# A change to a kernel

A Trainium2 kernel in Tile for eight cores. Each change is traced through the code before it is run; then its result is given, and at the end why.

## The inputs

From the reference program:

~~~python
D_MODEL = 1024
BATCH = 1
SEQ = 1024
DEPTH = 2
CTX_LEN = 256
GRID_W = 64
ROPE_BASE = 10000.0
Q_BLOCK = 128
EPS = 1e-6
D_MIX = D_MODEL
SSD_WIDTH = D_MIX // 2
SSD_HEAD_DIM = 64
SSD_HEADS = SSD_WIDTH // SSD_HEAD_DIM
SSD_GROUPS = 2
SSD_STATE = 128
SSD_CHUNK = 128
CONV_K = 5
XBC_DIM = SSD_WIDTH + 2 * SSD_GROUPS * SSD_STATE
GQA_WIDTH = D_MIX // 4
GQA_HEAD_DIM = 64
GQA_HEADS = GQA_WIDTH // GQA_HEAD_DIM
GQA_KV_HEADS = GQA_HEADS // 2
DIFF_WIDTH = D_MIX // 4
DIFF_V_DIM = 64
DIFF_HEADS = DIFF_WIDTH // DIFF_V_DIM
DIFF_QK_DIM = DIFF_V_DIM // 2
IN_SPLITS = (
    ("xbc", XBC_DIM), ("z", SSD_WIDTH), ("dt", 2 * SSD_HEADS),
    ("gq", GQA_HEADS * GQA_HEAD_DIM), ("gk", GQA_KV_HEADS * GQA_HEAD_DIM),
    ("gv", GQA_KV_HEADS * GQA_HEAD_DIM), ("gg", GQA_WIDTH),
    ("dq", 2 * DIFF_HEADS * DIFF_QK_DIM), ("dk", 2 * DIFF_HEADS * DIFF_QK_DIM),
    ("dv", DIFF_HEADS * DIFF_V_DIM), ("dg", DIFF_WIDTH),
)
IN_COLS = sum(s for _, s in IN_SPLITS)
~~~

The reference program's inputs, by name, type and shape, before any split over the cores:

~~~text
x: bfloat16 [1, 1024, 1024]
c: bfloat16 [1, 1024]
ctx: bfloat16 [1, 256, 1024]
c_ctx: bfloat16 [1024]
w_mod: bfloat16 [2, 1024, 3072]
b_mod: bfloat16 [2, 3072]
g_pre: bfloat16 [2, 1024]
g_post: bfloat16 [2, 1024]
w_in: bfloat16 [2, 1024, 3344]
conv_w: bfloat16 [2, 5, 1024]
conv_b: bfloat16 [2, 1024]
a_log_fwd: bfloat16 [2, 8]
a_log_bwd: bfloat16 [2, 8]
dt_bias_fwd: bfloat16 [2, 8]
dt_bias_bwd: bfloat16 [2, 8]
d_skip: bfloat16 [2, 8]
ssd_norm_g: bfloat16 [2, 512]
q_norm_g: bfloat16 [2, 64]
k_norm_g: bfloat16 [2, 64]
diff_lambda: bfloat16 [2, 4, 32]
diff_norm_g: bfloat16 [2, 64]
w_out: bfloat16 [2, 1024, 1024]
~~~

## The kernel

This version passes the check below. Parts that the changes do not touch are left out, as marked.

~~~python
# ... lines 1 to 3 stand in the diff
F32 = mybir.dt.float32
F16 = mybir.dt.float16
BF = mybir.dt.bfloat16
AF = mybir.ActivationFunctionType
OP = mybir.AluOpType
# ... lines 9 to 14 stand in the diff
        "x": (None, m, None),
        "ctx": (None, m, None),
        "w_mod": (None, None, m),
        "b_mod": (None, m),
    }
def _consts():
    i = np.arange(128)
    t, j = i % 32, i // 32
    le = (i[:, None] <= i[None, :]).astype(np.float32)
# ... lines 24 to 29 left out
    c16 = np.concatenate(
        [np.eye(128, dtype=np.float32), le, ge, gt, lt, np.ones((128, 128), np.float32), le * s, ge * s,
         le * blk, ge * blk, gt * blk, lt * blk, le * blk * s, ge * blk * s, bm4], 1).astype(np.float16)
    c32 = np.concatenate([np.eye(128, dtype=np.float32), (t[:, None] == t[None, :]).astype(np.float32), bm4], 1).astype(np.float32)
    n = np.arange(1024)
    rows, cols = n // 64, n % 64
    def ang(dim):
        q = dim // 4
        inv = (10000.0 ** (-np.arange(q, dtype=np.float32) / q)).astype(np.float32)
        return np.concatenate([rows[:, None] * inv, cols[:, None] * inv], 1).astype(np.float32)
    ag, ad = ang(64), ang(32)
# ... lines 41 to 106 stand in the diff
        stackA = cp.tile([122, 128], BF, name="stackA")
        early_loads()
        late_loads()
        def gate(t, dep):
            P.tensor_copy(t, dep)
        def load_w(l, gates, first=False):
            w = {}
            def ld(name, width, pieces, deps):
                t = cp.tile([128, 8 * width + min(width, 512)], BF, tag=name, name=name)
                tv = t[:, 0:8 * width].rearrange("p (k n) -> p k n", k=8)
                if name == "wzg":
                    w["wz"] = (t, tv, width)
                    w["wg"] = (t[:, 512:], tv[:, :, 512:], width)
# ... lines 120 to 137 stand in the diff
        def load_wo(l, dep):
# ... lines 139 to 145 stand in the diff
        id16 = cc(0)
        LE, GE, GT, LT, ONE, LES, GES = (cc(i) for i in range(1, 8))
        LEC, GEC, GTC, LTC, LECS, GECS = (cc(i) for i in range(8, 14))
        BM4 = cc(14, 4)
        id32, J4 = c32[:, 0:128], c32[:, 128:256]
        mhalf = cp.tile([128, 8], F32, name="mhalf")
        P.memset(mhalf[:], -0.5)
# ... lines 153 to 158 left out
        ps = psum()
# ... lines 160 to 171 left out
        def modulate(l):
            ps = psum()
            for t in range(3):
                for k in range(8):
                    T.matmul(ps[:, 4 * t:4 * t + 4], lhsT=wmt[:, l, k, 128 * t:128 * t + 128], rhs=s4[:, k, :], start=(k == 0), stop=(k == 7))
            m1 = sb([128, 3, 4], F32, "m1")
            V.tensor_copy(m1[:], ps[:, 0:12].rearrange("p (t f) -> p t f", f=4))
            ms = sb([128, 3, 2], F32, "modsend%d" % l)
            V.tensor_tensor(ms[:], m1[:, :, 0:2], m1[:, :, 2:4], OP.add)
            V.tensor_tensor(ms[:], ms[:], colB[:, 32 + 3 * l:35 + 3 * l].unsqueeze(2).to_broadcast([128, 3, 2]), OP.add)
# ... lines 182 to 191 stand in the diff
            A = cp.tile([128, 2, 8], F32, name="A%d" % l)
            B = cp.tile([128, 2, 8], F32, name="B%d" % l)
            mv = modall[l].rearrange("p m v -> p v m")
            gp = colB[:, 16 + 8 * l:24 + 8 * l].unsqueeze(1).to_broadcast([128, 2, 8])
            V.scalar_tensor_tensor(A[:], mv[:, :, 8:16], 1.0, gp, OP.add, OP.mult)
            V.tensor_copy(B[:], mv[:, :, 0:8])
            Am.append(A)
            Bm.append(B)
# ... lines 200 to 205 left out
        d0 = ms0[0:1, 0, 0:1]
# ... lines 207 to 212 left out
        gdram = [dp.tile([16, 128], F32, name="gdram%d" % l) for l in range(2)]
        Gc = cp.tile([128, 256], F32, name="Gc")
        Gl = []
        def load_G(l):
            mv = modall[l].rearrange("p m v -> p v m")
            gq = colA[:, 104 + 8 * l:112 + 8 * l].unsqueeze(1).to_broadcast([128, 2, 8])
            V.tensor_tensor(g32[:, l], mv[:, :, 16:24], gq, OP.mult)
            ps = psum()
# ... lines 221 to 234 stand in the diff
        vcs = cp.tile([128, 2, 65], F16, name="vcs")
        qaug = cp.tile([128, 5, 128], F16, name="qaug")
# ... lines 237 to 239 left out
        edges = cp.tile([128, 10, 64], F16, name="edges")
        vctx = cp.tile([128, 2, 6, 65], F16, name="vctx")
        V.memset(edges[:, 0:1, :], 0.0)
        V.memset(edges[:, 9:10, :], 0.0)
# ... lines 244 to 284 left out
        def build_diag(l):
            diag = cp.tile([128, 40, 128], BF, tag="diag", name="diag")
            cwb = cp.tile([128, 40], BF, tag="cwb", name="cwb")
            P.tensor_copy(cwb[:], colA[:, 40 * l:40 * l + 40])
            for a in range(0, 40, 20):
                P.affine_select(diag[:, a:a + 20, :], cwb[:, a:a + 20].unsqueeze(2).to_broadcast([128, 20, 128]), pattern=[[0, 20], [-1, 128]], compare_op=OP.is_equal, fill=0.0, base=0, channel_multiplier=1)
            return diag
        def norm1(l):
            junk = sb([128, 1024], F32, "big1")
            ss = sb([128, 2], F32, "ss")
            rs = sb([128, 2], F32, "rs")
# ... lines 296 to 312 left out
        def norm2(l, psu):
            u32 = sb([128, 8, 160], F32, "u32")
            uhi = sb([128, 8, 160], F16, "uhi")
            ulo = sb([128, 8, 160], F16, "ulo")
            for hf in range(2):
                for k in range(4):
                    kk = 4 * hf + k
# ... lines 320 to 328 left out
            for hf in range(2):
                for k in range(4):
                    kk = 4 * hf + k
# ... lines 332 to 336 left out
        for l in range(2):
            last = l == 1
# ... lines 339 to 341 left out
            u32, uhi, ulo = norm2(l, psu)
            def proj(ps, off, wn, c0, n, lo):
                tv = w[wn][1]
# ... lines 345 to 348 left out
            def projc(ps, off, wn, offs, n, lo):
                t, _, width = w[wn]
# ... lines 351 to 364 left out
            xbcT = sb([128, 8, 168], F16, "xbcT")
            for t0 in range(0, 8, 3):
                nt = min(3, 8 - t0)
                ps = pbig()
                for t in range(nt):
                    for k in range(8):
                        T.matmul(ps[:, 160 * t:160 * t + 160], lhsT=w["wx"][1][:, k, 128 * (t0 + t):128 * (t0 + t) + 128], rhs=uhi[:, k, :], start=(k == 0), stop=(k == 7))
                pv = ps[:, 0:160 * nt].rearrange("p (t n) -> p t n", n=160)
                S.activation(xbcT[:, t0:t0 + nt, 2:130], pv[:, :, 0:128], AF.Copy)
                V.tensor_copy(xbcT[:, t0:t0 + nt, 134:166], pv[:, :, 128:160])
                if t0 < 6:
                    P.tensor_tensor(ulo[:, 4 * (t0 // 3):4 * (t0 // 3) + 4], u32[:, 4 * (t0 // 3):4 * (t0 // 3) + 4], uhi[:, 4 * (t0 // 3):4 * (t0 // 3) + 4], OP.subtract)
# ... lines 377 to 386 stand in the diff
                diag = build_diag(0)
            psdt = psum()
            proj(psdt, 0, "wdt", 0, 16, False)
            t, _, width = w["wdt"]
# ... lines 391 to 414 left out
            def do_rope(E, src, n, d, tab, tg, out=None):
# ... lines 416 to 420 left out
                s0 = rope[:, tab + d:tab + d + hd].unsqueeze(1).to_broadcast([128, n, hd])
# ... lines 422 to 460 left out
            S.activation(ks2[:, :, 0:128], ps[:, 0:512].rearrange("p (s t) -> p s t", t=128), AF.Copy)
            V.tensor_copy(ks2[:, :, 128:160], ps[:, 512:640].rearrange("p (a b) -> p a b", b=32))
            ps = psum(F16)
            proj(psq, 256, "wqd", 0, 256, True)
            for i in range(3):
                T.transpose(ps[:, 128 * i:128 * i + 128], kaug[:, i, :], id16)
            S.activation(ks1[:, :, 0:128], ps[:, 0:256].rearrange("p (s t) -> p s t", t=128), AF.Copy)
            V.tensor_copy(ks1[:, :, 128:160], ps[:, 256:384].rearrange("p (a b) -> p a b", b=64)[:, :, 0:32])
            kr1 = cp.tile([128, 8, 2, 160], F16, tag="kr1", name="kr1")
# ... lines 470 to 481 stand in the diff
            V.tensor_tensor(dA[:, 0:16], dt[:, 0:16], nega[:, l], OP.mult)
            V.tensor_tensor(dA[:, 16:20], dt[:, 16:20], negac[:, l], OP.mult)
            dAx = sb([128, 4, 4], F16, "dAx")
            V.tensor_tensor(dAx[:], dA[:, 16:20].unsqueeze(1).to_broadcast([128, 4, 4]), BM4.unsqueeze(2).to_broadcast([128, 4, 4]), OP.mult)
            pse = psum()
            sp = [(0, GT, dA[:, 0:8]), (8, LT, dA[:, 8:16]), (16, LE, dA[:, 0:8]), (24, GE, dA[:, 8:16]), (32, ONE, dA[:, 0:16]),
                  (48, GTC, dA[:, 16:18]), (50, LTC, dA[:, 18:20]), (52, LEC, dA[:, 16:18]), (54, GEC, dA[:, 18:20]), (56, ONE, dAx[:].rearrange("p a b -> p (a b)"))]
            for o, m, r in sp:
                n = r.shape[1]
# ... lines 491 to 531 left out
            qn = normB(q3(psq[:, 0:256], 64), 4, r6q, rbc[:, 64 * l:64 * l + 64].unsqueeze(1).to_broadcast([128, 4, 64]), "q", V)
# ... lines 533 to 536 left out
            if not last:
                augq(P, qaug[:, 4:5], qnc[:, 0:1], 64)
                augq(P, daq[:, 8:10], qcv[:, 0:2], 32)
            daqv = daq[:].rearrange("p (t a) b -> p t (a b)", a=2)
# ... lines 541 to 557 stand in the diff
                S.activation(t_[:, 0:n], src, AF.Tanh, scale=0.5)
                V.scalar_tensor_tensor(out, t_[:, 0:n], 1.0, src, OP.add, OP.mult)
            def qtrans(dst, src, a, n):
                ps = psum(F16)
                for i in range(n):
                    T.transpose(ps[:, 128 * i:128 * i + 128], src(i), id16)
# ... lines 564 to 568 left out
            mx = sb([128, 12, 3], F32, "mx%d" % l)
            kcx = cp.tile([128, 6, 256], F16, tag="wv", name="kcx")
            def klat(ks):
                return kr1[:, :, ks, 0:128] if ks < 2 else kr2[:, :, ks - 2, 0:128]
# ... lines 573 to 577 left out
            def passA(*gr):
# ... lines 579 to 585 stand in the diff
                        else:
                            T.matmul(ps[:, 0:256], lhsT=qTA[rw, qs, :], rhs=kcx[rw, ks, :], start=True, stop=True)
                            V.tensor_reduce(mx[:, i, 2:3], ps[:, 0:256], AX.X, OP.max)
            osb = sb([128, 12, 65], F32, "osb")
# ... lines 590 to 596 stand in the diff
                    for i in gr:
# ... lines 598 to 622 left out
            snd = cp.tile([128, 8, 260], F32, tag="diag", name="snd1")
            uc = sb([128, 8, 164], F16, "uc")
            def conv(t0):
                nt = min(3, 8 - t0)
                ps = pbig()
                for t in range(nt):
                    row = 80 + 8 * l + t0 + t
# ... lines 630 to 633 left out
                tt = sb([128, 3, 164], F32, "convt")
                S.activation(tt[:, 0:nt], pv, AF.Tanh, scale=0.5)
                V.scalar_tensor_tensor(uc[:, t0:t0 + nt], tt[:, 0:nt], 1.0, pv, OP.add, OP.mult)
            ev = edges[:].rearrange("p r (t e) -> p r t e", e=8)
            left = ev[:, bass.ds(pid_v, 1)].rearrange("p a t e -> p (a t) e")
# ... lines 639 to 739 left out
            for d in range(2):
                xs = sb([128, 8, 64], F16, "xs%d" % d)
                V.tensor_tensor(xs[:], x3, dds[:, 8 * d:8 * d + 8].unsqueeze(2).to_broadcast([128, 8, 64]), OP.mult)
# ... lines 743 to 745 left out
                S.activation(snd[:, :, 64 * d:64 * d + 64], ps[:].rearrange("p (h d) -> p h d", d=64), AF.Copy)
            for d in range(2):
                ps = psum()
# ... lines 749 to 758 stand in the diff
            hist = cp.tile([128, 8, 256], F32, tag="wqd", name="hist")
            def hs(i, kd):
                return hist[:, i, 64 * kd:64 * kd + 64]
            def rc(i, kd):
                return rcv[:, i, 64 * kd:64 * kd + 64]
            def step(dst, src, i, kd):
                V.scalar_tensor_tensor(dst, src, rcv[:, i, 256 + kd:257 + kd], rc(i, kd), OP.mult, OP.add)
            def scan():
                step(hs(2, 2), rc(0, 2), 1, 2)
# ... lines 768 to 782 left out
            wo = load_wo(l, mx[0:1, 3, 0:1])
# ... lines 784 to 796 left out
            if not last:
                mxc = sb([128, 3], F32, "mxc")
# ... lines 799 to 805 stand in the diff
                    V.tensor_reduce(mxc[:, kd:kd + 1], ps[:, 0:256], AX.X, OP.max)
                V.tensor_scalar(qaug[:, 4, 64:65], mxc[:, 0:1], -1.0, None, OP.mult)
                V.tensor_scalar(daq[:, 8:10, 32], mxc[:, 1:3], -1.0, None, OP.mult)
            scan()
# ... lines 810 to 823 stand in the diff
                coef(1)
# ... lines 825 to 828 left out
            if not last:
# ... lines 830 to 836 stand in the diff
                    for t in range(2):
# ... lines 838 to 840 left out
                    S.activation(ptc[:, kd], ps[:, 0:256].rearrange("p (a b) -> p a b", a=2), AF.Exp, scale=(0.125 if kd == 0 else 32.0 ** -0.5))
# ... lines 842 to 855 left out
            ysb = sb([128, 512], F32, "ysb")
# ... lines 857 to 877 left out
                s4_ = sb([128, 4], F32, "ds" + tg)
# ... lines 879 to 885 left out
            def ssd_a(y, nh, off, eo, gate, cross, tg):
                for d in range(2):
                    t_ = sb([128, nh, 64], F32, "yo" + tg)
# ... lines 889 to 912 left out
            if not last:
# ... lines 914 to 918 left out
                for d in range(2):
                    for j in range(4):
                        T.matmul(ps[32 * j:32 * j + 32, 128 * d:128 * d + 128].rearrange("p (h d) -> p h d", d=64), lhsT=uc[:, 6 + j // 2, 132:164], rhs=r2[:, 2 * j:2 * j + 2, 128 + 64 * d:192 + 64 * d], start=True, stop=True, tile_position=(0, 32 * j))
                r1c = ssd_a(yscb[:], 2, [ps[:, 0:128], ps[:, 128:256]], 16, gcz[:, 0:128], True, "c")
# ... lines 923 to 929 stand in the diff
                        T.matmul(pso[n][:], lhsT=yT[:, c, 0:128], rhs=wo[:, c, 512 * n:512 * n + 512], start=(c == 0), stop=(c == 7))
            V.tensor_scalar(ytok[:, 0:4, :].rearrange("p a b -> p (a b)"), ysb[:], r1[:], None, OP.mult)
# ... lines 932 to 935 left out
            V.tensor_tensor(yT[:, 0:4, 0:128], pv[:, 0:4], sgc.unsqueeze(2).to_broadcast([128, 4, 128]), OP.mult)
# ... lines 937 to 945 left out
            jk = sb([128, 1024], F32, "big1")
# ... lines 947 to 952 left out
            td = sb([128, 1024], F32, "big2")
            if last:
                hallt = cp.tile([128, 8704], BF, tag="wx", name="hallt")
            for n in range(2):
                sl = slice(512 * n, 512 * n + 512)
                V.scalar_tensor_tensor(td[:, sl], pso[n][:], ro_[:], Gl[l][:, sl], OP.mult, OP.mult)
                if not last:
                    V.tensor_tensor(h[:, sl], h[:, sl], td[:, sl], OP.add)
                else:
# ... lines 962 to 972 stand in the diff
                V.tensor_scalar(ytc[:, 0, :], yscb[:], r1c[:], None, OP.mult)
                att_d2(ddc, r4c, 1, gcz[:, 192:256].unsqueeze(1), ytc[:, 1:2, 64:128])
                ps = psum(F16)
                T.transpose(ps[:, 0:128], ytc[:, 0, :], id16)
                V.tensor_tensor(yT[:, 0:4, 128:160], ps[:, 0:128].rearrange("p (a b) -> p a b", a=4), sgc.unsqueeze(2).to_broadcast([128, 4, 32]), OP.mult)
# ... lines 978 to 985 left out
                for c in range(8):
                    for j in range(4):
                        T.matmul(ps[32 * j:32 * j + 32, 0:256], lhsT=yT[:, c, 128:160], rhs=wo[:, c, 256 * j:256 * j + 256], start=(c == 0), stop=(c == 7), tile_position=(0, 32 * j))
                sc1 = sb([128, 1], F32, "sc1")
                S.activation(jk[:, 0:256], ps[:, 0:256], AF.Square, accum_out=sc1[:])
# ... lines 991 to 994 left out
                rstd(rc1[:], sc1[:], 1, 1.0 / 1024, EPS)
# ... lines 996 to 1002 stand in the diff
~~~

## The check

Each version is built for the chip and then run in the instruction-level simulator with its race detector on. The run must end, and the outputs must be finite and agree with the reference within bounds. A version can fail by a data race, a semaphore race, a deadlock, NaN or inf, wrong values, a read of memory that it has not written, or a refusal by the build. The simulator fills memory that was never written with NaN and refuses most reads of bytes that still belong to an earlier tile. Tile gives a tile its slot at its first write; tiles of one tag take their slots in the order in which the code first writes them, while other ready work may be reordered; a deadlock over slots is found when the kernel is built. The race detector takes semaphore waits and drains, with what follows from them, as order. Queue order serves between TensorE's matmuls and transposes, except in the row-tile case below; on another engine it does not order a compute instruction's write after an earlier compute instruction's read, whatever the distance. It also counts as data races, when nothing orders them, two engines on one PSUM bank and 32-partition quadrant, reads included; two matmuls from different row tiles of one tiling mode into one bank and quadrant; and two Pool instructions in which different Q7 cores both read or both write the same 16 partitions, the cores being counted from each operand's start partition. A wait on an engine's compute instruction covers its earlier compute instructions. Most reads of SBUF or PSUM bytes last written under another tensor's name are refused, padding included.

## Change 1, to the kernel above

~~~diff
--- before.py
+++ after.py
@@ -1,3 +1,6 @@
+import contextlib
+import heapq
+import itertools
 import numpy as np
 from concourse import mybir
 import concourse.bass as bass
@@ -9,6 +12,241 @@
 AX = mybir.AxisListType
 G8 = [list(range(8))]
 EPS = 1e-6
+SIZES = {'wx': 17408, 'wzg': 17408, 'kr2': 12288, 'diag': 10240, 'wqd': 9216, 'wv': 6912, 'vr': 6240, 'u32': 5120, 'kr1': 5120, 'r2': 4096, 'big1': 4096, 'big2': 4096, 'Gl': 4096, 'xbcT': 2688, 'rt1e': 2048, 'rt2e': 2048, 'u32b': 2048, 'ysb': 2048, 'th_a': 2048, 'th_b': 2048, 'convt': 1968, 'rt1k': 1024, 'sqq': 1024, 'qnq': 1024, 'xs0': 1024, 'xs1': 1024, 'dql': 1024, 'g32t': 512, 'cwb': 80}
+ESZ = {F32: 4, F16: 2, BF: 2}
+ISAP = bass.AP
+class Lazy:
+    def __init__(self, tile, proto, chain=()):
+        self.tile, self.proto, self.chain = tile, proto, chain
+    def _do(self, name, *a, **k):
+        return Lazy(self.tile, getattr(self.proto, name)(*a, **k), self.chain + ((name, a, k),))
+    def __getitem__(self, key):
+        return self._do("__getitem__", key)
+    def rearrange(self, *a, **k):
+        return self._do("rearrange", *a, **k)
+    def unsqueeze(self, *a):
+        return self._do("unsqueeze", *a)
+    def to_broadcast(self, *a):
+        return self._do("to_broadcast", *a)
+    @property
+    def shape(self):
+        return self.proto.shape
+    def resolve(self):
+        ap = self.tile.view()
+        for name, a, k in self.chain:
+            ap = getattr(ap, name)(*a, **k)
+        return ap
+class Dyn:
+    def __init__(self, cls, shape, dt):
+        self.cls, self.shape, self.dt, self.slot, self.left, self.uid = cls, shape, dt, None, 0, ("dyn", id(self))
+        self.idx = len(cls.keep)
+        cls.keep.append(self)
+    def view(self, slot=None):
+        ap = self.cls.phys[self.slot if slot is None else slot][:, :]
+        if self.dt != F32:
+            ap = ap.bitcast(self.dt)
+        return shaped(ap, self.shape)
+class DynClass:
+    def __init__(self, phys, window):
+        self.phys, self.free, self.keep, self.first, self.window = phys, list(range(len(phys))), [], 0, window
+    def admits(self, d):
+        while self.keep[self.first].slot is not None:
+            self.first += 1
+        return len(self.free) > 0 and (d.idx - self.first) <= self.window[min(len(self.free), len(self.window)) - 1]
+    def tile(self, shape, dt):
+        d = Dyn(self, shape, dt)
+        return Lazy(d, d.view(0))
+def shaped(ap, shape):
+    n = int(np.prod(shape[1:]))
+    ap = ap[0:shape[0], 0:n]
+    if len(shape) > 2:
+        nm = "abcde"[:len(shape) - 1]
+        ap = ap.rearrange("p (%s) -> p %s" % (" ".join(nm), " ".join(nm)), **{c: int(v) for c, v in zip(nm, shape[1:])})
+    return ap
+def is_ap(x):
+    return isinstance(x, (Lazy, ISAP))
+def box(x):
+    ap = x.proto if isinstance(x, Lazy) else x
+    key = x.tile.uid if isinstance(x, Lazy) else ap.name
+    sp = str(ap.space)
+    if "SB" not in sp and "PSUM" not in sp or ap.symbolic:
+        return key, 0, 1 << 30, 0, 1 << 40
+    row = ap.ap[0][0]
+    off = ap.offset % row if row else 0
+    p0 = ap.start_partition()
+    ext = sum((n - 1) * s for s, n in ap.ap[1:]) + 1
+    es = ESZ[ap.dtype]
+    return key, p0, p0 + ap.ap[0][1], off * es, (off + ext) * es
+def nfree(x):
+    ap = x.proto if isinstance(x, Lazy) else x
+    return int(np.prod([int(v) for v in ap.shape[1:]]))
+class Op:
+    __slots__ = ("eng", "fn", "reads", "writes", "dur", "lat", "nbytes", "deps", "succ", "prio", "nd", "start", "end", "avail", "seq", "dyns", "hold")
+class Proxy:
+    def __init__(self, rec, eng, real):
+        self.rec, self.eng, self.real = rec, eng, real
+    def __getattr__(self, name):
+        def call(*a, **k):
+            self.rec.call(self.eng, self.real, name, a, k)
+        return call
+def cost(eng, name, a, k):
+    aps = [x for x in list(a) + list(k.values()) if is_ap(x)]
+    n = max(nfree(x) for x in aps)
+    if eng == "PE":
+        out = a[0]
+        c = nfree(out)
+        f = 4 if any((x.proto if isinstance(x, Lazy) else x).dtype == F32 for x in aps[1:]) else 1
+        return max(c, 64) * f / 1900.0
+    if eng == "DVE":
+        fast = name in ("tensor_tensor", "tensor_copy", "tensor_scalar") and all((x.proto if isinstance(x, Lazy) else x).dtype != F32 and "PSUM" not in str((x.proto if isinstance(x, Lazy) else x).space) for x in aps)
+        return 0.07 + n / (1900.0 if fast else 960.0)
+    if eng == "ACT":
+        return 0.12 + n / 1400.0
+    d = 0.1 + n / (1050.0 if name in ("affine_select", "memset") else 570.0)
+    if OP.pow in a:
+        d += 0.35
+    return d
+class Rec:
+    def __init__(self):
+        self.ops = []
+        self.hist = {}
+        self.last = {}
+    def add(self, eng, fn, reads, writes, dur, lat, nbytes=0):
+        o = Op()
+        o.eng, o.fn, o.dur, o.lat, o.nbytes = eng, fn, dur, lat, nbytes
+        o.seq = len(self.ops)
+        o.deps, o.succ = set(), []
+        o.dyns = []
+        for x in list(reads) + list(writes):
+            if isinstance(x, Lazy) and x.tile not in o.dyns:
+                o.dyns.append(x.tile)
+        for x, wr in [(x, False) for x in reads] + [(x, True) for x in writes]:
+            key, p0, p1, b0, b1 = box(x)
+            hs = self.hist.setdefault(key, [])
+            keepl = []
+            for h in hs:
+                (q0, q1, c0, c1, hw, hop) = h
+                if hop is o:
+                    keepl.append(h)
+                    continue
+                if (wr or hw) and q0 < p1 and p0 < q1 and c0 < b1 and b0 < c1:
+                    o.deps.add(hop)
+                    if wr and p0 <= q0 and q1 <= p1 and b0 <= c0 and c1 <= b1 and not isinstance(x, Lazy):
+                        continue
+                elif isinstance(x, Lazy) and eng == "PE" and hop.eng == "PE" and wr and hw:
+                    o.deps.add(hop)
+                keepl.append(h)
+            keepl.append((p0, p1, b0, b1, wr, o))
+            self.hist[key] = keepl
+        if eng == "SP":
+            if eng in self.last:
+                o.deps.add(self.last[eng])
+            self.last[eng] = o
+        self.ops.append(o)
+        return o
+    def call(self, eng, real, name, a, k):
+        writes = [a[0] if a and is_ap(a[0]) else k["out"]]
+        if k.get("accum_out") is not None:
+            writes.append(k["accum_out"])
+        reads = [x for x in list(a[1:]) + [v for kk, v in k.items() if kk not in ("out", "accum_out")] if is_ap(x)]
+        def fn():
+            rs = lambda x: x.resolve() if isinstance(x, Lazy) else x
+            getattr(real, name)(*[rs(x) for x in a], **{kk: rs(v) for kk, v in k.items()})
+        if name == "dma_start":
+            out = k["out"]
+            ap = out.proto if isinstance(out, Lazy) else out
+            nb = int(np.prod([int(v) for v in ap.shape])) * ESZ[ap.dtype]
+            self.add(eng, fn, reads, writes, {"SP": 0.38, "ACT": 0.4, "POOL": 0.5}[eng], 0.0, nb)
+        else:
+            self.add(eng, fn, reads, writes, cost(eng, name, a, k), 0.2 if eng in ("PE", "ACT") else 0.08)
+    def schedule(self):
+        ops = self.ops
+        for o in ops:
+            for d in o.deps:
+                d.succ.append(o)
+        for o in reversed(ops):
+            tail = max([s.prio for s in o.succ], default=0.0)
+            extra = o.lat if not o.nbytes else 2.5 + o.nbytes / 350e3
+            o.prio = tail + o.dur + extra
+        left = {}
+        for o in ops:
+            o.nd = len(o.deps)
+            for d in o.dyns:
+                d.left += 1
+        engs = ["POOL", "PE", "DVE", "ACT", "SP"]
+        ready = {e: [] for e in engs}
+        pend = {e: [] for e in engs}
+        free = {e: 0.0 for e in engs}
+        dmaq = 0.0
+        ev = []
+        tie = itertools.count()
+        for o in ops:
+            if o.nd == 0:
+                heapq.heappush(ready[o.eng], (-o.prio, o.seq, o))
+        t = 0.0
+        order = []
+        times = [0.0]
+        done = 0
+        n = len(ops)
+        rel = []
+        while done < n:
+            while ev and ev[0][0] <= t + 1e-9:
+                _, _, kind, o = heapq.heappop(ev)
+                if kind == 0:
+                    heapq.heappush(ready[o.eng], (-o.prio, o.seq, o))
+                elif kind == 1:
+                    o.cls.free.append(o.slot)
+            progress = False
+            for e in engs:
+                if free[e] > t + 1e-9 or not ready[e]:
+                    continue
+                skipped = []
+                pick = None
+                while ready[e]:
+                    it = heapq.heappop(ready[e])
+                    o = it[2]
+                    need = [d for d in o.dyns if d.slot is None]
+                    if all(d.cls.admits(d) for d in need):
+                        pick = o
+                        break
+                    skipped.append(it)
+                for it in skipped:
+                    heapq.heappush(ready[e], it)
+                if pick is None:
+                    continue
+                o = pick
+                for d in o.dyns:
+                    if d.slot is None:
+                        d.slot = d.cls.free.pop(0)
+                o.start = t
+                o.end = t + o.dur
+                free[e] = o.end
+                if o.nbytes:
+                    st = max(o.end + 0.5, dmaq)
+                    dmaq = st + o.nbytes / 350e3
+                    o.avail = dmaq + 1.6
+                else:
+                    o.avail = o.end + o.lat
+                order.append(o)
+                done += 1
+                progress = True
+                for d in o.dyns:
+                    d.left -= 1
+                    if d.left == 0:
+                        heapq.heappush(ev, (o.avail, next(tie), 1, d))
+                for s in o.succ:
+                    s.nd -= 1
+                    if s.nd == 0:
+                        r = 0.0
+                        for d in s.deps:
+                            r = max(r, d.end if (d.eng == s.eng and not d.nbytes) else d.avail)
+                        heapq.heappush(ev, (r, next(tie), 0, s))
+                heapq.heappush(ev, (o.end, next(tie), 2, None))
+            if not progress:
+                if not ev:
+                    raise RuntimeError("schedule stuck with %d of %d" % (done, n))
+                t = max(t, ev[0][0])
+        return order
 def input_shard_spec():
     m = ("core_a", "core_b", "hbm")
     return {
@@ -41,66 +279,86 @@
     rope = np.concatenate([np.cos(ag), np.cos(ag), -np.sin(ag), np.sin(ag), np.cos(ad), np.cos(ad), -np.sin(ad), np.sin(ad)], 1).astype(np.float32)
     jsel = (np.arange(4)[:, None] == j[None, :]).astype(np.float32).astype(np.float16)
     return c16, c32, rope, jsel
-def kernel(tc, ins, outs, dbg=None):
+def kernel(tc, ins, outs):
     nc = tc.nc
-    V, S, P, T = nc.vector, nc.scalar, nc.gpsimd, nc.tensor
+    rec = Rec()
+    V, S, P, T, Q = (Proxy(rec, e, x) for e, x in (("DVE", nc.vector), ("ACT", nc.scalar), ("POOL", nc.gpsimd), ("PE", nc.tensor), ("SP", nc.sync)))
     c16n, c32n, ropen, jseln = _consts()
     c16d = nc.inline_tensor(c16n, name="c16tab")
     c32d = nc.inline_tensor(c32n, name="c32tab")
     roped = nc.inline_tensor(ropen, name="ropetab")
     jseld = nc.inline_tensor(jseln, name="jseltab")
     w_in, w_out = ins["w_in"], ins["w_out"]
-    import contextlib
     st = contextlib.ExitStack()
     with st:
-        cp = st.enter_context(tc.sbuf_pool(name="cp", bufs=1))
-        wk = cp
-        pt = st.enter_context(tc.sbuf_pool(name="pt", bufs=4))
-        pp = st.enter_context(tc.psum_pool(name="pp", bufs=2))
-        pa = st.enter_context(tc.psum_pool(name="pa", bufs=2))
-        pb = st.enter_context(tc.psum_pool(name="pb", bufs=4))
+        cpool = st.enter_context(tc.sbuf_pool(name="cp", bufs=1))
+        ppool = st.enter_context(tc.psum_pool(name="pp", bufs=1))
+        class Static:
+            def __init__(self):
+                self.phys = {}
+            def tile(self, shape, dt, tag=None, name=None):
+                key = tag or name
+                nb = int(np.prod(shape[1:])) * ESZ[dt]
+                if key not in self.phys:
+                    w = (max(SIZES.get(key, 0), nb) + 3) // 4
+                    self.phys[key] = cpool.tile([128, w], F32, name="t_" + key)
+                ap = self.phys[key][:, :]
+                if dt != F32:
+                    ap = ap.bitcast(dt)
+                return shaped(ap, shape)
+        cp = Static()
+        pclass = DynClass([ppool.tile([128, 512], F32, name="bank%d" % i) for i in range(8)], (0, 1, 4, 12, 30))
+        ptclass = DynClass([cpool.tile([128, 640], F32, name="ptb%d" % i) for i in range(4)], (0,))
         dp = st.enter_context(tc.tile_pool(name="dp", bufs=1, space=bass.MemoryType.DRAM))
         def psum(dt=F32):
-            return pp.tile([128, 512] if dt == F32 else [128, 1024], dt, tag="p", name="ps")
+            return pclass.tile([128, 512] if dt == F32 else [128, 1024], dt)
         def pbig():
-            return pb.tile([128, 512], F32, tag="b", name="psb")
+            return pclass.tile([128, 512], F32)
         share = {"osb": "big1", "qTA": "rt1e", "qTB": "rt2e", "yT": "xbcT", "ondl": "u32", "Lm8_1": "ysb", "rt1q": "rt1e",
                  "rt2q": "rt2e", "rt1d": "convt", "rt2d": "rt1k", "yjk": "th_a", "yol": "th_b", "ytok": "u32b", "rr8_0": "u32", "rr8_1": "u32b", "ongl": "convt", "hb0": "xs0", "hb1": "xs1", "xsc0": "sqq", "xsc1": "qnq", "tdc": "dql"}
         def sb(shape, dt, tag):
-            return wk.tile(shape, dt, tag=share.get(tag, tag), name=tag)
+            return cp.tile(shape, dt, tag=share.get(tag, tag), name=tag)
+        def xch(*parts):
+            def fn():
+                with tc.collective(replica_groups=G8, shared_outs=[p[0] for p in parts], sems=len(parts)) as c_:
+                    incs = [c_.remote_dma_broadcast_einops(p[1][0], p[1][1], remote_sem=sem, **p[2]) for p, sem in zip(parts, c_.sems)]
+                    for p, sem, inc in zip(parts, c_.sems, incs):
+                        c_.wait_inc(sem, inc, acquire=[p[0]])
+            nb = sum(int(np.prod([int(v) for v in p[0].shape])) * ESZ[p[0].dtype] for p in parts)
+            rec.add("POOL", fn, [p[1][1] for p in parts], [p[0] for p in parts], 0.15 * len(parts), 1.9 + nb / 360e3)
         pid_sp = nc.sync.partition_id()
         pid_v = nc.vector.partition_id()
         stackB = cp.tile([38, 128], BF, name="stackB")
-        nc.sync.dma_start(out=stackB[0:8, :], in_=ins["c"][0, :].rearrange("(a b) -> a b", b=128))
-        nc.sync.dma_start(out=stackB[8:16, :], in_=ins["c_ctx"][:].rearrange("(a b) -> a b", b=128))
+        Q.dma_start(out=stackB[0:8, :], in_=ins["c"][0, :].rearrange("(a b) -> a b", b=128))
+        Q.dma_start(out=stackB[8:16, :], in_=ins["c_ctx"][:].rearrange("(a b) -> a b", b=128))
         c16 = cp.tile([128, c16n.shape[1]], F16, name="c16")
-        nc.scalar.dma_start(out=c16[:, 0:128], in_=c16d[:, 0:128])
-        nc.scalar.dma_start(out=stackB[16:32, :], in_=ins["g_pre"][:, :].rearrange("l (a b) -> (l a) b", b=128))
-        nc.scalar.dma_start(out=stackB[32:38, :], in_=ins["b_mod"][:, :].rearrange("l (a b) -> (l a) b", b=128))
+        S.dma_start(out=c16[:, 0:128], in_=c16d[:, 0:128])
+        S.dma_start(out=stackB[16:32, :], in_=ins["g_pre"][:, :].rearrange("l (a b) -> (l a) b", b=128))
+        S.dma_start(out=stackB[32:38, :], in_=ins["b_mod"][:, :].rearrange("l (a b) -> (l a) b", b=128))
         wmt = cp.tile([128, 2, 8, 384], BF, tag="kr2", name="wmt")
-        nc.sync.dma_start(out=wmt[:, 0], in_=ins["w_mod"][0].rearrange("(k p) n -> p k n", p=128))
+        Q.dma_start(out=wmt[:, 0], in_=ins["w_mod"][0].rearrange("(k p) n -> p k n", p=128))
         xb = cp.tile([128, 1024], BF, tag="r2", name="xb")
-        nc.sync.dma_start(out=xb[:], in_=ins["x"][0])
+        Q.dma_start(out=xb[:], in_=ins["x"][0])
         cb = cp.tile([128, 256], BF, name="cb")
         for j in range(4):
-            nc.sync.dma_start(out=cb[32 * j:32 * j + 32, :], in_=ins["ctx"][0, :, 256 * j:256 * j + 256])
+            Q.dma_start(out=cb[32 * j:32 * j + 32, :], in_=ins["ctx"][0, :, 256 * j:256 * j + 256])
         c32 = cp.tile([128, 260], F32, name="c32")
-        nc.sync.dma_start(out=c32[:], in_=c32d[:, :])
+        Q.dma_start(out=c32[:], in_=c32d[:, :])
         def late_loads():
             ro = 0
             for nm, n in (("q_norm_g", 128), ("k_norm_g", 128), ("diff_lambda", 256), ("dt_bias_fwd", 16), ("dt_bias_bwd", 16), ("a_log_fwd", 16), ("a_log_bwd", 16), ("d_skip", 16)):
                 src = ins[nm]
                 src = src[:, :, :].rearrange("a b c -> (a b c)") if len(src.shape) == 3 else src[:, :].rearrange("a b -> (a b)")
-                nc.gpsimd.dma_start(out=rowc[0:1, ro:ro + n], in_=src.unsqueeze(0))
+                P.dma_start(out=rowc[0:1, ro:ro + n], in_=src.unsqueeze(0))
                 rof[nm] = ro
                 ro += n
         def early_loads():
-            nc.scalar.dma_start(out=stackA[0:80, :], in_=ins["conv_w"][:, :, :].rearrange("l k (t b) -> (l k t) b", b=128))
-            nc.scalar.dma_start(out=stackA[80:96, :], in_=ins["conv_b"][:, :].rearrange("l (t b) -> (l t) b", b=128))
-            nc.scalar.dma_start(out=stackA[96:104, :], in_=ins["ssd_norm_g"][:, :].rearrange("l (t b) -> (l t) b", b=128))
-            nc.scalar.dma_start(out=stackA[104:120, :], in_=ins["g_post"][:, :].rearrange("l (t b) -> (l t) b", b=128))
+            S.dma_start(out=stackA[0:80, :], in_=ins["conv_w"][:, :, :].rearrange("l k (t b) -> (l k t) b", b=128))
+            S.dma_start(out=stackA[80:96, :], in_=ins["conv_b"][:, :].rearrange("l (t b) -> (l t) b", b=128))
+            S.dma_start(out=stackA[96:104, :], in_=ins["ssd_norm_g"][:, :].rearrange("l (t b) -> (l t) b", b=128))
+            S.dma_start(out=stackA[104:120, :], in_=ins["g_post"][:, :].rearrange("l (t b) -> (l t) b", b=128))
             for b in range(2):
-                nc.scalar.dma_start(out=stackA[120:122, 64 * b:64 * b + 64], in_=ins["diff_norm_g"][:, :])
+                S.dma_start(out=stackA[120:122, 64 * b:64 * b + 64], in_=ins["diff_norm_g"][:, :])
         rope = cp.tile([128, 192], F32, name="rope")
         rowc = cp.tile([1, 592], BF, name="rowc")
         rof = {}
@@ -120,18 +378,18 @@
                 for (d0, s0, n), dep in zip(pieces, deps):
                     if dep is not None:
                         gate(tv[0:1, 0, d0:d0 + 1], dep)
-                    nc.sync.dma_start(out=tv[:, :, d0:d0 + n], in_=w_in[l, :, s0:s0 + n].rearrange("(k p) n -> p k n", p=128))
+                    Q.dma_start(out=tv[:, :, d0:d0 + n], in_=w_in[l, :, s0:s0 + n].rearrange("(k p) n -> p k n", p=128))
                 w[name] = (t, tv, width)
             ld("wdt", 16, [(0, 1536, 16)], [None])
             ld("wx", 1024, [(0, 0, 512), (512, 512, 512)], gates[0:2])
             if first:
-                nc.sync.dma_start(out=rope[:], in_=roped[bass.ds(pid_sp * 128, 128), :])
-                nc.sync.dma_start(out=c16[:, 128:], in_=c16d[:, 128:])
+                Q.dma_start(out=rope[:], in_=roped[bass.ds(pid_sp * 128, 128), :])
+                Q.dma_start(out=c16[:, 128:], in_=c16d[:, 128:])
             ld("wqg", 384, [(0, 1552, 384)], gates[2:3])
             ld("wqd", 512, [(0, 2320, 512)], gates[3:4])
             if first:
                 gate(wmt[0:1, 1, 0, 0:1], gates[3])
-                nc.sync.dma_start(out=wmt[:, 1], in_=ins["w_mod"][1].rearrange("(k p) n -> p k n", p=128))
+                Q.dma_start(out=wmt[:, 1], in_=ins["w_mod"][1].rearrange("(k p) n -> p k n", p=128))
             ld("wv", 384, [(0, 1936, 128), (128, 2832, 256)], [gates[4], None])
             ld("wzg", 1024, [(0, 1024, 512), (512, 2064, 256), (768, 3088, 256)], [gates[5], gates[6], None])
             return w
@@ -139,7 +397,7 @@
             wo = cp.tile([128, 8, 1024], BF, tag="wzg", name="wo")
             for a in range(2):
                 gate(wo[0:1, 4 * a, 0:1], dep)
-                nc.sync.dma_start(out=wo[:, 4 * a:4 * a + 4, :], in_=w_out[l, 512 * a:512 * a + 512, :].rearrange("(k p) n -> p k n", p=128))
+                Q.dma_start(out=wo[:, 4 * a:4 * a + 4, :], in_=w_out[l, 512 * a:512 * a + 512, :].rearrange("(k p) n -> p k n", p=128))
             return wo
         def cc(i, n=128):
             return c16[:, 128 * i:128 * i + n]
@@ -182,10 +440,7 @@
             return ms
         def modexch(l, ms):
             ma = cp.tile([128, 8, 6], F32, name="modall%d" % l)
-            with tc.collective(replica_groups=G8, shared_outs=[ma[:]], sems=1) as c_:
-                (rv,) = c_.sems
-                inc = c_.remote_dma_broadcast_einops(ma[:], ms[:].rearrange("p t v -> p (t v)"), remote_sem=rv, repeat="R p f -> S p R f")
-                c_.wait_inc(rv, inc, acquire=[ma[:]])
+            xch((ma[:], (ma[:], ms[:].rearrange("p t v -> p (t v)")), dict(repeat="R p f -> S p R f")))
             modall.append(ma[:].rearrange("p r (t v) -> p (r t) v", v=2))
         Am, Bm = [], []
         def coef(l):
@@ -221,14 +476,14 @@
             T.transpose(ps[0:16, 0:128], g32[:, l].rearrange("p v j -> p (v j)"), id32)
             g32t = cp.tile([16, 128], F32, tag="g32t", name="g32t")
             V.tensor_copy(g32t[:], ps[0:16, 0:128])
-            nc.sync.dma_start(out=gdram[l][:], in_=g32t[:])
+            Q.dma_start(out=gdram[l][:], in_=g32t[:])
             gflat = gdram[l][:].rearrange("(v j) p -> v (j p)", v=2)
             g = cp.tile([128, 1024], F32, tag="Gl", name="Gl%d" % l)
             Gl.append(g)
-            nc.sync.dma_start(out=g[:], in_=gflat[0].partition_broadcast(128))
+            Q.dma_start(out=g[:], in_=gflat[0].partition_broadcast(128))
             if l == 0:
                 for j in range(4):
-                    nc.sync.dma_start(out=Gc[32 * j:32 * j + 32, :], in_=gflat[1, 256 * j:256 * j + 256].partition_broadcast(32))
+                    Q.dma_start(out=Gc[32 * j:32 * j + 32, :], in_=gflat[1, 256 * j:256 * j + 256].partition_broadcast(32))
         ks1 = cp.tile([128, 2, 160], F16, name="ks1")
         ks2 = cp.tile([128, 4, 160], F16, name="ks2")
         vsv = cp.tile([128, 6, 65], F16, name="vsv")
@@ -377,10 +632,7 @@
             es = sb([128, 8, 8], F16, "es")
             for i, a in enumerate((2, 128, 134, 164)):
                 P.tensor_copy(es[:, :, 2 * i:2 * i + 2], xbcT[:, :, a:a + 2])
-            with tc.collective(replica_groups=G8, shared_outs=[edges[:]], sems=1) as c_:
-                (rv,) = c_.sems
-                inc = c_.remote_dma_broadcast_einops(edges[:, 1:9, :], es[:].rearrange("p t e -> p (t e)"), remote_sem=rv, repeat="R p f -> S p R f")
-                c_.wait_inc(rv, inc, acquire=[edges[:]])
+            xch((edges[:], (edges[:, 1:9, :], es[:].rearrange("p t e -> p (t e)")), dict(repeat="R p f -> S p R f")))
             if l == 0:
                 const_prep()
                 const_prep2()
@@ -470,12 +722,7 @@
             if l == 0:
                 ms1 = modulate(1)
             kr2 = cp.tile([128, 8, 4, 160], F16, tag="kr2", name="kr2")
-            with tc.collective(replica_groups=G8, shared_outs=[kr1[:], kr2[:]], sems=2) as c_:
-                ra, rb = c_.sems
-                i1 = c_.remote_dma_broadcast_einops(kr1[:].rearrange("p r s t -> p r (s t)"), ks1[:].rearrange("p s t -> p (s t)"), remote_sem=ra, repeat="R p f -> S p R f")
-                i2 = c_.remote_dma_broadcast_einops(kr2[:].rearrange("p r s t -> p r (s t)"), ks2[:].rearrange("p s t -> p (s t)"), remote_sem=rb, repeat="R p f -> S p R f")
-                c_.wait_inc(ra, i1, acquire=[kr1[:]])
-                c_.wait_inc(rb, i2, acquire=[kr2[:]])
+            xch((kr1[:], (kr1[:].rearrange("p r s t -> p r (s t)"), ks1[:].rearrange("p s t -> p (s t)")), dict(repeat="R p f -> S p R f")), (kr2[:], (kr2[:].rearrange("p r s t -> p r (s t)"), ks2[:].rearrange("p s t -> p (s t)")), dict(repeat="R p f -> S p R f")))
             dt = sb([128, 20], F32, "dt")
             V.scalar_tensor_tensor(dt[:], dtv[:], 0.0, dta[:], OP.max, OP.add)
             dA = sb([128, 20], F16, "dA")
@@ -541,17 +788,13 @@
             V.tensor_copy(vcs[:, :, 0:64], q3(psv[:, 384:512], 64))
             vr = cp.tile([128, 8, 390], F16, tag="vr", name="vr")
             vcd = dp.tile([8, 128, 130], F16, tag="vcd%d" % l, name="vcd%d" % l)
-            with tc.collective(replica_groups=G8, shared_outs=[vr[:], vcd[:]], sems=2) as c_:
-                ra, rb = c_.sems
-                i1 = c_.remote_dma_broadcast_einops(vcd[:], vcs[:].rearrange("p a b -> p (a b)"), remote_sem=ra, repeat="R p f -> S R p f")
-                i2 = c_.remote_dma_broadcast_einops(vr[:], vsv[:].rearrange("p a b -> p (a b)"), remote_sem=rb, repeat="R p f -> S p R f")
-                c_.wait_inc(ra, i1, acquire=[vcd[:]])
-                c_.wait_inc(rb, i2, acquire=[vr[:]])
+            xch((vcd[:], (vcd[:], vcs[:].rearrange("p a b -> p (a b)")), dict(repeat="R p f -> S R p f")))
+            xch((vr[:], (vr[:], vsv[:].rearrange("p a b -> p (a b)")), dict(repeat="R p f -> S p R f")))
             for t in range(2):
                 for b in range(4):
                     src = vcd[4 * t + b].rearrange("(j q) (v d) -> q j v d", j=4, v=2)
-                    nc.sync.dma_start(out=vctx[32 * b:32 * b + 32, t, 0:2, :], in_=src[:, 0::2, 0, :])
-                    nc.sync.dma_start(out=vctx[32 * b:32 * b + 32, t, 2:6, :], in_=src[:, :, 1, :])
+                    Q.dma_start(out=vctx[32 * b:32 * b + 32, t, 0:2, :], in_=src[:, 0::2, 0, :])
+                    Q.dma_start(out=vctx[32 * b:32 * b + 32, t, 2:6, :], in_=src[:, :, 1, :])
             L8 = [intra_L(8, rr8, (GT, LT), d) for d in range(2)]
             def silu2(out, src, n, tag):
                 t_ = sb([128, 512], F32, "th_" + tag)
@@ -579,7 +822,7 @@
                 for ch in range(3):
                     for i in gr:
                         qs, ks, rw = head(i)
-                        ps = pa.tile([128, 512], F32, tag="a", name="psa")
+                        ps = pclass.tile([128, 512], F32)
                         if ch < 2:
                             T.matmul(ps[:], lhsT=qTA[rw, qs, :], rhs=klat(ks)[rw, 4 * ch:4 * ch + 4], start=True, stop=True)
                             V.tensor_reduce(mx[:, i, ch:ch + 1], ps[:], AX.X, OP.max)
@@ -590,7 +833,7 @@
             pts = {}
             def passS(*gr):
                 for i in gr:
-                    pts[i] = pt.tile([128, 10, 128], F16, tag="pt", name="pt")
+                    pts[i] = ptclass.tile([128, 10, 128], F16)
                 for ch in range(3):
                     tiles = {}
                     nkt = 4 if ch < 2 else 2
@@ -749,10 +992,7 @@
                 T.matmul(ps[:], lhsT=bt[:, 2, :], rhs=xscs[d][:].rearrange("p j h d -> p (j h d)"), start=True, stop=True)
                 S.activation(snd[:, :, 128 + 64 * d:192 + 64 * d], ps[:].rearrange("p (h d) -> p h d", d=64), AF.Copy)
             rcv = cp.tile([128, 8, 260], F32, tag="wx", name="rcv1")
-            with tc.collective(replica_groups=G8, shared_outs=[rcv[:]], sems=1) as c_:
-                (rv,) = c_.sems
-                inc = c_.remote_dma_broadcast_einops(rcv[:], snd[:], remote_sem=rv, rearrange="R p S f -> S p R f")
-                c_.wait_inc(rv, inc, acquire=[rcv[:]])
+            xch((rcv[:], (rcv[:], snd[:]), dict(rearrange="R p S f -> S p R f")))
             passS(1)
             passA(6, 7)
             passV(0)
@@ -799,7 +1039,7 @@
                 krow = [(0, slice(0, 128)), (1, slice(0, 64)), (1, slice(64, 128))]
                 for kd in range(3):
                     a, rw = krow[kd]
-                    ps = pa.tile([128, 512], F32, tag="a", name="psa")
+                    ps = pclass.tile([128, 512], F32)
                     for j in range(4):
                         ks = j // 2 if kd == 0 else 2 + j
                         T.matmul(ps[32 * j:32 * j + 32, 0:256], lhsT=qcA[rw, a, 32 * j:32 * j + 32], rhs=kcx[rw, ks, :], start=True, stop=True, tile_position=(rw.start, 32 * j))
@@ -810,14 +1050,7 @@
             s2 = cp.tile([128, 8, nk], BF, tag="big2", name="s2_%d" % l)
             S.activation(s2[:], hist[:, :, 0:nk], AF.Copy)
             r2 = cp.tile([128, 8, nk], BF, tag="r2", name="r2_%d" % l)
-            with tc.collective(replica_groups=G8, shared_outs=[r2[:]], sems=1) as c_:
-                (rv,) = c_.sems
-                inc = c_.remote_dma_broadcast_einops(r2[:], s2[:], remote_sem=rv, rearrange="R p S f -> S p R f")
-                c_.wait_inc(rv, inc, acquire=[r2[:]])
-            if not last:
-                m_ = [mx[0:1, i, 0:1] for i in range(12)]
-                wnext = load_w(1, [m_[4], m_[4], m_[6], m_[6], None, None, None])
-                diag_next = build_diag(1)
+            xch((r2[:], (r2[:], s2[:]), dict(rearrange="R p S f -> S p R f")))
             passV(4, 5)
             passS(8, 9)
             if l == 0:
@@ -830,7 +1063,7 @@
                 qtrans(qcB, qs_c, 0, 2)
                 Gms2 = intra_G(2, 1, [B4], [C4], (LECS, GECS))
                 L2 = [intra_L(2, rr2, (GTC, LTC), d) for d in range(2)]
-                ptc = pt.tile([128, 3, 2, 128], F16, tag="pt", name="ptc")
+                ptc = ptclass.tile([128, 3, 2, 128], F16)
                 for kd in range(3):
                     a, rw = krow[kd]
                     ps = pbig()
@@ -923,7 +1156,7 @@
             dsc = colA[:, 120 + l:121 + l]
             sgc = colA[:, 96 + 4 * l:100 + 4 * l]
             yT = sb([128, 8, 160], F16, "yT")
-            pso = [pa.tile([128, 512], F32, tag="a", name="pso") for _ in range(2)]
+            pso = [pclass.tile([128, 512], F32) for _ in range(2)]
             def oproj(cs):
                 for c in cs:
                     for n in range(2):
@@ -962,11 +1195,8 @@
                     hb = sb([128, 512], BF, "hb%d" % n)
                     V.tensor_tensor(hb[:], h[:, sl], td[:, sl], OP.add)
                     hall = hallt[:, 4096 * n:4096 * n + 4096].rearrange("p (r c) -> p r c", r=8)
-                    with tc.collective(replica_groups=G8, shared_outs=[hall], sems=1) as c_:
-                        (rv,) = c_.sems
-                        inc = c_.remote_dma_broadcast_einops(hall, hb[:], remote_sem=rv, repeat="R p f -> S p R f")
-                        c_.wait_inc(rv, inc, acquire=[hall])
-                    nc.sync.dma_start(out=outs[0][0, :, sl].rearrange("(r p) c -> p r c", p=128), in_=hall)
+                    xch((hall, (hall, hb[:]), dict(repeat="R p f -> S p R f")))
+                    Q.dma_start(out=outs[0][0, :, sl].rearrange("(r p) c -> p r c", p=128), in_=hall)
             if not last:
                 att_g(oc[:, 0:1], 1, gcz[:, 128:192].unsqueeze(1), ytc[:, 1:2, 0:64], "c")
                 ddc, r4c = att_d1(oc[:, 1:3], 1, "c")
@@ -996,7 +1226,9 @@
                 tdc = sb([128, 256], F32, "tdc")
                 V.scalar_tensor_tensor(tdc[:], ps[:, 0:256], rc1[:], Gc[:], OP.mult, OP.mult)
                 V.tensor_tensor(hc[:], hc[:], tdc[:], OP.add)
-                w = wnext
-                diag = diag_next
-            if dbg is not None:
-                dbg(tc, l, locals())
+                m_ = [mx[0:1, i, 0:1] for i in range(12)]
+                w = load_w(1, [m_[4], m_[4], m_[6], m_[6], None, None, None])
+                diag = build_diag(1)
+        with tc.manual_schedule(engines={mybir.EngineType.Pool, mybir.EngineType.PE, mybir.EngineType.DVE, mybir.EngineType.Activation}):
+            for o in rec.schedule():
+                o.fn()
~~~

### Trace

1. The hunks in order.
- Imports, then `SIZES`, `Lazy`, `Dyn`, `DynClass`, `box`, `Rec`: instructions are recorded, sorted by a list scheduler, then emitted.
- `V,S,P,T,Q` become proxies. `Static` makes one F32 tile per tag. `pclass` has 8 PSUM banks, `ptclass` 4 SBUF slots of 640 F32.
- DMAs on sync, scalar and gpsimd go through `Q`, `S`, `P`.
- All collectives become `xch`; the vcd/vr pair is split into two.
- The `pa`, `pb`, `pp`, `pt` tiles become `pclass` or `ptclass` tiles.
- `load_w(1)` and `build_diag(1)` move to the end of layer 0; `dbg` goes.
- Emission runs inside `tc.manual_schedule` over Pool, PE, DVE and Activation.

2. Do the static tiles hold every tenant? A tile takes `max(SIZES, nb)` at first use. wx: (8·1024+512)·2 = 17408; `hallt` 8704·2 = 17408; `rcv1` 8·260·4 = 8320. wqd: (4096+512)·2 = 9216; `hist` 8·256·4 = 8192. wv: 3456·2 = 6912; `kcx` 3072. kr2: `wmt` 2·8·384·2 = 12288; `kr2` 10240. diag: 40·128·2 = 10240; `snd1` 8320. wzg 17408 against `wo` 16384. r2: `xb` 2048, `r2` at most 4096. u32 5120. xbcT 2688 against `yT` 2560. dql 1024 against `tdc` 1024. `wqg` is absent from the table, but its first use is already 6912. All printed tenants fit; some shared tags have unseen tenants.

3. Space: the pt slots are 4·640·4 = 10240 bytes, equal to the old 4·(10·128·2). Tags are otherwise sized as their largest tenant, as a pool would. PSUM is 8·2 KiB, formerly 2+2+4 banks. Nothing grows.

4. Does one physical name cause refused reads? `kr2` after `wmt`, or `yT` after `xbcT`, are now views of one tensor, so the other-name refusal cannot fire between tenants. What remains is that each read sees its own tenant's data, which rests on emission order.

5. Can recording lose a dependence? `call` takes `a[0]` or `k["out"]` as write, adds `accum_out`, and takes every other AP, scalars in `scale=` or `bias=` included, as a read. A write meets earlier reads and writes through `(wr or hw)` with box overlap; a read meets earlier writes. A box spans first to last byte, so strides only make it larger. Pruning happens after `o.deps.add(hop)` and only when the new write covers the old entry, so the order stays transitive. `load_w` for layer 1: the gate writes `tv[0:1,0,..]`, the `Q` DMA overlaps it, and projections read later. Kept.

6. Do the bytes of DRAM tiles count? For non-SB, non-PSUM spaces `box` returns the whole range, keyed by name. `gdram` written then read, and `vcd` written by `xch` then read by sixteen `Q` DMAs, are therefore ordered in recording, and Tile orders them again from the emitted APs. The `acquire=[p[0]]` of each `wait_inc` is retained.

7. Accumulation groups in one bank. In `modulate`, groups t=0, 1, 2 write columns 0-3, 4-7 and 8-11, each with `start=(k == 0)`. The Trainium skill on PSUM says a starting matmul clears the written-bits over the whole bank in its quadrants, so interleaving t=1,k=0 between t=0,k=3 and k=4 would lose a sum. Can the heap do that, since the boxes are disjoint? The branch `elif isinstance(x, Lazy) and eng == "PE" and hop.eng == "PE" and wr and hw` adds the dependence anyway. Lazy entries are not pruned. PE writes in one tile keep program order.

8. Bank reuse. A slot returns to `free` only when `d.left == 0`, i.e. every op of that tenant is already in `order`. The new tenant's ops therefore follow in emission, and they resolve to the same bank tile, so Tile makes the matmul wait for the old reader. The first tenant takes slot 0 by `free.pop(0)`; later ones take whichever came back. Row tiles 0 and 64 of `passA` take successive tenants with a DVE `tensor_reduce` between, which gives a real wait chain.

9. Two engines on one bank: `S.activation(xbcT...)` and `V.tensor_copy(...)` read one `ps`, and recording puts no edge between them for these two reads. The skill page on PSUM makes such reads a collision. Now both are views of one bank tile, and Tile serialises same-bank pairs of two engines within a tensor. Manual order does not replace Tile's waits. No conflict follows.

10. Deadlock across engines? `o.fn()` runs in one total order that respects the recorded edges, and Tile's edges point from earlier to later emission. Each manual engine follows that same order; SP entries are chained in recording too. No cycle can be formed there.

11. Can the list scheduler itself get stuck? PSUM windows are (0,1,4,12,30): with one bank free only the oldest unplaced tile is admitted; with five or more free, up to 30 ahead. A stall can come when the oldest tile waits on another unplaced tile while younger ones hold the rest, or from a tile created and never used, which would pin `first`. The pt window (0,) admits in creation order: `passS` tiles, with `ptc` after 8 and 9, the old tag order. Printed creations all have uses (`ps` in `passA`, `pso`, `krow`). Tiles in the left-out lines cannot be checked.

12. Collectives. Every core emits the same Pool order, so sends and waits match. Does the remote write wait for local readers of a reused static tile? `edges` was already one tile over both layers with `shared_outs=[edges[:]]`, and `hall` was already a slice; the collective's dependences on `shared_outs` serve kr1, kr2, vr and rcv likewise. Splitting vcd and vr keeps one semaphore per exchange.

13. Moved weights. `wx` is rewritten after the `rcv1` reads, `wv` after `kcx`, `wzg` after `wo` in the final `oproj` and context matmuls, `diag` after `snd1` was sent. All those readers are recorded earlier, so their edges exist. `w` and `diag` are set before layer 1 records; `wnext` has no printed use left.

14. Operand forms. `bitcast` gives [128,1024] F16 over a bank for transposes, 16-bit output as before. `Lazy` supports indexing, rearrange, unsqueeze and to_broadcast, which cover the calls printed on PSUM tiles. `pid_v` and `pid_sp` are still read on their own engines before use.

15. Weighing: no printed line gives a race, a stale read or a wrong order. The riskiest access is a matmul into a recycled or shared bank; it is closed by the `d.left == 0` release with Tile's waits, and by the PE `elif` edge. The residual danger is a stuck schedule from unseen tiles or a builder refusal. The version should pass.

Verdict before the run: it passes the check (chance of passing: 76 in 100).

### Result

The version passed the check.

## Why change 1 passed

A near version produced NaN or inf:

~~~text
concourse.bass_interp.WorkerFailure: Worker process crashed during simulation: 1 (exit code 1), 2 (exit code 1), 3 (exit code 1), 4 (exit code 1), 5 (exit code 1), 6 (exit code 1), 7 (exit code 1), 8 (exit code 1)
Worker 1 raised bass_rust.NonfiniteError: dt.float32@bank5_105_set:[[512, 128], [1, 256]]_acted has 11625 nonfinite elements, 35.4766845703125%
(The other workers' errors are in this exception's `raised`, and on stderr.)
~~~

From that version to this one:

~~~diff
--- before.py
+++ after.py
@@ -1052,8 +1052,4 @@
             r2 = cp.tile([128, 8, nk], BF, tag="r2", name="r2_%d" % l)
             xch((r2[:], (r2[:], s2[:]), dict(rearrange="R p S f -> S p R f")))
-            if not last:
-                m_ = [mx[0:1, i, 0:1] for i in range(12)]
-                wnext = load_w(1, [m_[4], m_[4], m_[6], m_[6], None, None, None])
-                diag_next = build_diag(1)
             passV(4, 5)
             passS(8, 9)
@@ -1231,6 +1227,7 @@
                 V.scalar_tensor_tensor(tdc[:], ps[:, 0:256], rc1[:], Gc[:], OP.mult, OP.mult)
                 V.tensor_tensor(hc[:], hc[:], tdc[:], OP.add)
-                w = wnext
-                diag = diag_next
+                m_ = [mx[0:1, i, 0:1] for i in range(12)]
+                w = load_w(1, [m_[4], m_[4], m_[6], m_[6], None, None, None])
+                diag = build_diag(1)
         with tc.manual_schedule(engines={mybir.EngineType.Pool, mybir.EngineType.PE, mybir.EngineType.DVE, mybir.EngineType.Activation}):
             for o in rec.schedule():
~~~

The easiest place to break is the reload of layer 1's weights. `Static.tile` hands every tenant of a tag the same physical tile, so no new tenant waits for the old one's release. `Rec.add` orders accesses only as they are recorded: a write waits for earlier reads, while a later read gets the newest bytes. This rule comes from the code.

The near version recorded `wnext = load_w(1, ...)` before `passV(4, 5)` and `passS(8, 9)`. That call fills tag `wv`, where `kcx` lies, and tag `wzg`, where `wo` lies. `oproj` therefore reads layer 1 weights, and so do layer 0's later score matmuls over `kcx`, whose lines are left out, with bf16 bits taken as F16. Both tenants share one tile name, so no stale-read refusal could fire. The message shows 11625 nonfinite of 128·256 = 32768 elements at an activation on `bank5`. Likely this is an Exp over context scores after `kcx` was lost; the message names the bank, but neither its tenant nor the lost tile.

The passing version records `w = load_w(1, ...)` after the last `hc` update. Every printed reader of the old tenants then comes first, and the load waits for it. In the kernel before the change, the early call was protected by Tile's pool: a tile of a tag got its slot only when the earlier one was released.

On a chip. No chip run of this version is shown, and a pass in the simulator leaves that open.

The trace in hindsight. The forecast was right. Step 13 decided it: "All those readers are recorded earlier, so their edges exist" is exactly what separates the two versions, although step 15 ranked recycled PSUM banks as the riskier access. The byte counts of steps 2 and 3 and the admission windows of step 11 recount correctly. One sentence of step 8 is false, without effect on the verdict: later tenants do not simply "take whichever came back", since `free.pop(0)` and `free.append` make a first-in, first-out list, so the untouched banks 1 to 7 go out before any returned one. The result settles step 11's doubt about a stuck schedule from unseen tiles, step 15's about a builder refusal, and step 2's about unseen tenants, for this build only. Steps 2 and 11 leaned on tiles in left-out lines and said so; steps 9 and 12 leaned on Tile's dependences over emitted access patterns, which no printed line shows.

To carry over. When rotating pool tiles are replaced by one fixed tile per tag, check that each new tenant's first write is recorded after the old tenant's last read. A prefetch that used to wait for a slot now simply overwrites.
